# A change to a kernel

A Trainium2 kernel in raw Bass. Each change is traced through the code before it is run; then its result is given, and at the end why.

## The inputs

From the reference program:

~~~python
D_MODEL = 2048
BATCH = 1
SEQ = 256
DEPTH = 1
HEAD_DIM = 128
A_Q_HEADS = 8
A_KV_HEADS = 2
A_GROUP = A_Q_HEADS // A_KV_HEADS
A_HALF_WINDOW = 128
B_PATTERNS = ((128, 1), (512, 4), (2048, 16))
B_GROUPS = 3
B_HEADS_PER_GROUP = 4
B_HEADS = B_GROUPS * B_HEADS_PER_GROUP
B_HALF_SPAN = 64
N_BUCKETS = 32
MAX_DISTANCE = 1024
N_ATTN_HEADS = A_Q_HEADS + B_HEADS
PEER_HEADS = 8
PEER_NKEYS = 128
PEER_EXPERTS = PEER_NKEYS * PEER_NKEYS
PEER_QDIM = 256
PEER_TOPK = 16
PEER_TOKEN_BLOCK = 128
EPS = 1e-6
A_Q_W = A_Q_HEADS * HEAD_DIM
A_KV_W = A_KV_HEADS * HEAD_DIM
B_W = B_HEADS * HEAD_DIM
B_OUT_W = B_HEADS_PER_GROUP * HEAD_DIM
IN_WIDTH = A_Q_W + 2 * A_KV_W + 3 * B_W + 2 * D_MODEL
kernel_name = "hybrid_gated_swa_dilated_peer"
_drawn_inputs = setup_inputs
def setup_inputs(seed: int = 0) -> dict:
    key = jax.random.key(seed)
    ks = jax.random.split(key, 16)
    f32 = jnp.float32
    nrm = lambda k, shape, scale: jax.random.normal(k, shape, f32) * scale
    return {
        "x": nrm(ks[0], (BATCH, SEQ, D_MODEL), 1.0),
        "rel_bias": nrm(ks[1], (N_BUCKETS, N_ATTN_HEADS), 0.5),
        "norm_mix_g": 1.0 + nrm(ks[2], (DEPTH, D_MODEL), 0.01),
        "w_in": nrm(ks[3], (DEPTH, D_MODEL, IN_WIDTH), D_MODEL ** -0.5),
        "sink_a": nrm(ks[4], (DEPTH, A_Q_HEADS), 0.5),
        "w_oa": nrm(ks[5], (DEPTH, A_Q_W, D_MODEL), A_Q_W ** -0.5),
        "w_ob": nrm(ks[6], (DEPTH, B_OUT_W, D_MODEL), B_OUT_W ** -0.5),
        "w_out": nrm(ks[7], (DEPTH, D_MODEL, D_MODEL), D_MODEL ** -0.5),
        "norm_ffn_g": 1.0 + nrm(ks[8], (DEPTH, D_MODEL), 0.01),
        "peer_wq": nrm(ks[9], (DEPTH, D_MODEL, PEER_HEADS * PEER_QDIM), D_MODEL ** -0.5),
        "peer_keys": nrm(ks[10], (DEPTH, PEER_HEADS, 2, PEER_NKEYS, PEER_QDIM // 2), (PEER_QDIM // 2) ** -0.5),
        "peer_u": nrm(ks[11], (DEPTH, PEER_EXPERTS, D_MODEL), D_MODEL ** -0.5),
        "peer_v": nrm(ks[12], (DEPTH, PEER_EXPERTS, D_MODEL), PEER_HEADS ** -0.5),
        "norm_final_g": 1.0 + nrm(ks[13], (D_MODEL,), 0.01),
    }
def setup_inputs(seed=0):
    import zlib
    import numpy as np
    out = dict(_drawn_inputs(seed))
    spreads = {}
    factors = {'norm_mix_g': 6.396, 'sink_a': 8.0, 'norm_ffn_g': 22.984, 'norm_final_g': 30.776}
    for name, (base, spread) in spreads.items():
        noise = np.random.default_rng([zlib.crc32(name.encode()), seed]).standard_normal(out[name].shape)
        drawn = base * np.exp(spread * noise) if base else spread * noise
        out[name] = __import__('jax').numpy.asarray(drawn.astype(out[name].dtype))
    for name, factor in factors.items():
        out[name] = (out[name] * factor).astype(out[name].dtype)
    return out
~~~

## The kernel

This version passes the check below. Parts that the changes do not touch are left out, as marked.

~~~python
from contextlib import ExitStack
import numpy as np
import concourse.bass as bass
from concourse import mybir
F32 = mybir.dt.float32
F32R = mybir.dt.float32r
BF16 = mybir.dt.bfloat16
U32 = mybir.dt.uint32
ALU = mybir.AluOpType
ACT = mybir.ActivationFunctionType
AX = mybir.AxisListType
P = 128
T = 256
TT = T // P
D = 2048
KT = D // P
HD = 128
A_Q, A_KV = 8, 2
A_GROUP = A_Q // A_KV
B_G, B_S = 3, 4
B_H = B_G * B_S
HEADS = A_Q + B_H
B_PATTERNS = ((128, 1), (512, 4), (2048, 16))
N_BUCKETS, MAX_DISTANCE = 32, 1024
SCALE = HD ** -0.5
PH, NK, TOPK = 8, 128, 16
HC = 2 * PH
EPS = 1e-6
NEG = -1e30
LOWEST = -3.0e38
CW = 1024
RAW, LOS = 4, 2
BODY = 4
N_QK, N_V, N_GATE = A_Q + B_H + A_KV + B_H, A_KV + B_H, 2 * KT
CHUNKS = {"qk": 2 * N_QK, "v": 2 * N_V, "gate": 2 * N_GATE, "oa": KT, "ob": KT // 2,
          "out": 2 * KT, "pq": 2 * HC, "u": 2 * NK, "down": 2 * NK}
BLOCKS = {"qk": N_QK, "v": N_V, "gate": N_GATE, "oa": KT, "ob": KT, "out": KT, "pq": HC, "u": NK}
CHUNK0, BLOCK0 = {}, {}
# ... lines 39 to 43 left out
N_BIAS = 384
N_DELTA = 512
SLANT = 4
FLIP0 = CHUNKS["qk"] // BODY - HEADS // 2
N_ROWS = N_BUCKETS + 1 + B_G
def bias_rows():
    delta = np.arange(N_DELTA) - (T - 1)
    half = N_BUCKETS // 2
    exact = half // 2
    n = np.abs(delta)
    nf = np.maximum(n, 1).astype(np.float32)
    large = exact + (np.log(nf / np.float32(exact)) / np.float32(np.log(MAX_DISTANCE / exact))
                     * np.float32(half - exact)).astype(np.int32)
    bucket = np.where(delta > 0, half, 0) + np.where(n < exact, n, np.minimum(large, half - 1))
    rows = np.zeros((N_ROWS, N_DELTA), np.float32)
    rows[bucket, np.arange(N_DELTA)] = 1.0
    rows[N_BUCKETS] = np.where(n <= 128, 0.0, NEG)
    for g, (window, d) in enumerate(B_PATTERNS):
        inside = (delta % d == 0) & (n <= window // 2 // d * d)
        rows[N_BUCKETS + 1 + g] = np.where(inside, 0.0, NEG)
    return rows
def head_kinds():
    kinds = np.zeros((1 + B_G, HEADS), np.float32)
    kinds[0, :A_Q] = 1.0
    for g in range(B_G):
        kinds[1 + g, A_Q + g * B_S:A_Q + (g + 1) * B_S] = 1.0
    return kinds
UR = TT * PH + 1
U0 = UR + 2
J_KEPT = 2 * U0 - 1
PAIRS = T // 2
UG = U0 + PAIRS // BODY
TURN_BANKS = (2, 3, 4, 6, 7)
TURNS = len(TURN_BANKS)
ATT_PARTS = ((0, 4), (4, 8), (8, A_Q + B_S - 1), (A_Q + B_S - 1, A_Q + B_S))
class Steps:
    def __init__(self, eng, sem):
        self.eng, self.sem, self.base, self.n, self.it, self.per, self.first = eng, sem, 0, 0, None, 0, 0
    def loop(self, it, per, first=0):
        self.it, self.per, self.first, self.n = it, per, first, 0
    def end_loop(self, count):
        assert self.n == self.per, (self.n, self.per)
        self.base += self.per * count
        self.it, self.n = None, 0
    def did(self, ins):
        ins.then_inc(self.sem, 1)
        self.n += 1
        return ins
    def wait(self):
        at = self.base + self.n
        self.eng.wait_ge(self.sem, at if self.it is None else self.it * self.per + (at - self.first * self.per))
    def flat(self):
        self.base += self.n
        self.n = 0
def run(eng, body, name, *fs, steps=None, per=0, carried=(), carry=False):
    count = CHUNKS[name] // BODY
    def late(it, s):
        for f, lag in fs:
            if s >= lag or not (isinstance(it, int) and it == 0):
                f(it, s - lag)
    def first(it, s):
        carried_out(carried, s)
        late(it, s)
    body(name, 0, first)
    if steps:
        steps.flat()
    with eng.Fori(1, count) as it:
        if steps:
            steps.loop(it, per, 1)
        body(name, it, late)
    if steps:
        steps.end_loop(count - 1)
    left = [(f, lag, count) for f, lag in fs]
    if carry:
        return left
    for s in range(BODY):
        carried_out(left, s)
    if steps:
        steps.flat()
def carried_out(left, s):
    for f, lag, count in left:
        if s < lag:
            f(count, s - lag)
def build(nc, A, out):
    with ExitStack() as ctx:
        def sem(name):
            return ctx.enter_context(nc.semaphore(name))
        total = nc.sbuf_bytes_remaining // 32 * 32 - 32
        ctx.enter_context(nc.sbuf_tensor("slab", [P, total], mybir.dt.uint8))
        base = nc.sbuf_base - total
        KB = 1024
        RING, MOVE = base, base + 40 * KB
        ARENA = MOVE + 32 * KB
        MISC = ARENA + 128 * KB
        end = base + total
        def at(name, off, shape, dt=F32):
            return nc.alloc_sbuf_tensor_at(name, shape, dt, offset=off)
# ... lines 141 to 143 left out
        move = at("move", MOVE, [P, KT, 2 * T], F32R)
        misc = [MISC]
        def small(name, shape, dt=F32):
            n = int(np.prod(shape[1:])) * 4
            t = at(name, misc[0], shape, dt)
            misc[0] += -(-n // 32) * 32
            assert misc[0] <= end, name
            return t
        upper = [small(f"upper{i}", [P, T]) for i in range(2)]
        ident_at = misc[0]
        ident = small("ident", [P, P])
        ones = small("ones", [P, P])
        flip = small("flip", [P, P])
        g_mix = small("g_mix", [P, KT])
        g_ffn = small("g_ffn", [P, KT])
        sinks = small("sinks", [P, A_Q])
# ... lines 160 to 164 left out
        rstd_in = nc.alloc_sbuf_tensor_at("rstd_in", [P, T], F32, offset=one_at)
        one_i = small("one_i", [P, 2, P])
        one_j = [small(f"one_j{i}", [P, 2, P]) for i in range(2)]
        zero = nc.alloc_sbuf_tensor_at("zero", [P, 512], BF16, offset=ident_at)
        iota128 = nc.alloc_sbuf_tensor_at("iota128", [P, P], F32, offset=ident_at + 2 * P * 4)
        act_hi = [at(f"act_hi{i}", one_at + i * KB, [P, T], F32R) for i in range(2)]
        act_lo = [at(f"act_lo{i}", one_at + (2 + i) * KB, [P, T], F32R) for i in range(2)]
        qk = at("qk", ARENA, [P, N_QK, T])
        v_nat = at("v_nat", ARENA + 34 * KB, [P, TT, N_V, HD])
        gates = at("gates", ARENA + 48 * KB, [P, 2 * KT, T])
        bias = at("bias", ARENA + 80 * KB, [P, HEADS, N_BIAS])
        prob = at("prob", ARENA + 110 * KB, [P, 2, B_G, T])
# ... lines 177 to 180 left out
        x_t = at("x_t", ARENA + 48 * KB, [P, KT, T])
        x_sq = at("x_sq", ARENA + 64 * KB, [P, KT, T])
        rows_sb = at("rows_sb", ARENA + 116 * KB, [N_ROWS, N_DELTA])
        table_sb = at("table_sb", ARENA + 118 * KB, [N_ROWS, HEADS])
        line_sb = at("line_sb", ARENA + 110 * KB, [HEADS, N_DELTA])
        ssq = at("ssq", ARENA + 122 * KB, [P, T])
        ssq_b = at("ssq_b", ARENA + 126 * KB, [P, T])
        mean = at("mean", ARENA + 123 * KB, [P, T])
        rstd = at("rstd", ARENA + 124 * KB, [P, T])
        work = at("work", ARENA + 125 * KB, [P, T])
        hankel = at("hankel", ARENA + 48 * KB, [P, HEADS, N_BIAS])
        att = at("att", ARENA + 80 * KB, [P, A_Q + B_S, 2 * T], F32R)
        merged = [at(f"merged{i}", ARENA + (104 + i) * KB, [P, T]) for i in range(4)]
        x_again = at("x_again", ARENA, [P, KT, T])
# ... lines 195 to 223 left out
        ps = [ctx.enter_context(nc.psum_tensor(f"ps{i}", [P, 512], F32)) for i in range(8)]
        line_dram = nc.dram_tensor("line_scratch", [HEADS * N_DELTA], F32)
        x1_dram = nc.dram_tensor("x1_scratch", [P, TT * D], F32)
        small_in, g_in, const_in, x_in = sem("small_in"), sem("g_in"), sem("const_in"), [sem(f"x_in{q}") for q in range(4)]
        keys_in, x_again_in, bias_in = sem("keys_in"), sem("x_again_in"), sem("bias_in")
# ... lines 229 to 233 left out
        block_summed = sem("block_summed")
        dve_step = sem("dve_step")
        consts = sem("consts")
        settled = sem("settled")
        line_sum, line_ready, line_out = sem("line_sum"), sem("line_ready"), sem("line_out")
        bias_flipped, bias_ready = sem("bias_flipped"), sem("bias_ready")
        sq_ready, ssq_ready, ssq_sum = sem("sq_ready"), sem("ssq_ready"), sem("ssq_sum")
        inv_ready, root_ready = sem("inv_ready"), sem("root_ready")
        x_hi, halves_added = sem("x_hi"), sem("halves_added")
        norm_ready, norm_hi, move_ready = sem("norm_ready"), sem("norm_hi"), sem("move_ready")
# ... lines 244 to 258 left out
        iota_ready, found_turned, experts_ready = sem("iota_ready"), sem("found_turned"), sem("experts_ready")
# ... lines 260 to 268 left out
        def flat(ap):
            return ap.rearrange("p a t -> p (a t)")
        def pick1(t, i):
            return flat(t[:, bass.ds(i, 1), :])
        @block.sync
        def _(sp):
            def load(name, it, s, first=False):
                c = CHUNK0[name] + BODY * it + s
                if not first:
                    sp.wait_ge(lo_ready, c - RAW + 1)
                src = A["w_" + name][bass.ds(BODY * it + s, 1), :, :].rearrange("a p n -> p (a n)")
                sp.dma_start(raw[s][:], src).then_inc(raw_landed[s], 16)
            sp.dma_start(g_mix[:], A["g_mix"]).then_inc(g_in, 16)
            for q in range(4):
                sp.dma_start(x_t[:, 4 * q:4 * q + 4, :], A["x_t"][:, 4 * q:4 * q + 4, :]).then_inc(x_in[q], 16)
            load("qk", 0, 0, first=True)
            load("qk", 0, 1, first=True)
            sp.dma_start(rows_sb[:], A["bias_rows"]).then_inc(small_in, 16)
            sp.dma_start(table_sb[0:N_BUCKETS, :], A["rel_bias"]).then_inc(small_in, 16)
            sp.dma_start(table_sb[N_BUCKETS:N_ROWS, :], A["head_kinds"]).then_inc(small_in, 16)
            load("qk", 0, 2, first=True)
            load("qk", 0, 3, first=True)
            sp.dma_start(flip[:], A["flip"]).then_inc(const_in, 16)
            sp.dma_start(ident[:], A["ident"]).then_inc(const_in, 16)
            sp.dma_start(g_ffn[:], A["g_ffn"]).then_inc(const_in, 16)
            sp.dma_start(sinks[:], spread(A["sink_a"], A_Q)).then_inc(const_in, 16)
            sp.wait_ge(line_ready, 1)
            sp.dma_start(line_dram.ap().rearrange("(h m) -> h m", h=HEADS), line_sb[:]).then_inc(line_out, 16)
            for s in range(BODY):
                load("qk", 1, s)
            sp.wait_ge(line_out, 16)
            sp.wait_ge(move_ready, 4)
            sp.wait_ge(ssq_ready, 2)
            for n in range(HEADS // SLANT):
                sp.dma_start(hankel[:, n * SLANT:(n + 1) * SLANT, :], slant(line_dram, n * SLANT, SLANT)
                             ).then_inc(bias_in, 16)
                for s in range(BODY):
                    load("qk", n + 2, s)
            with sp.Fori(HEADS // SLANT + 2, CHUNKS["qk"] // BODY) as it:
                for s in range(BODY):
                    load("qk", it, s)
            for name in ("v", "gate", "oa", "ob"):
# ... lines 311 to 348 left out
            sp.wait_ge(y_out, 16 * 2 * TT)
        @block.gpsimd
        def _(pool):
            for q in range(4):
                part = x_t[:, 4 * q:4 * q + 4, :]
                pool.wait_ge(x_in[q], 16)
                nc.gpsimd.tensor_tensor(x_sq[:, 4 * q:4 * q + 4, :], part, part, ALU.mult).then_inc(sq_ready, 1)
            pool.wait_ge(block_summed, BLOCK0["v"] + 2)
            with pool.Fori(0, A_Q) as h:
                pool.wait_ge(scores_done, h + 1)
# ... lines 359 to 406 left out
        def _(a):
            def hi_of(cb, it, s):
                slot = s % RAW
                a.wait_ge(raw_landed[slot], it * 16 + (cb // 4 + s // 4) * 16 + 16)
                a.wait_ge(chunk_used, it * BODY + cb + s + 1)
                nc.scalar.copy(hi[slot][:], raw[slot][:]).then_inc(hi_ready, 1)
# ... lines 413 to 418 left out
            def body(name, it, after=None, used_by=None):
                c0, b0 = CHUNK0[name], BLOCK0[name]
                for s in range(BODY):
                    hi_of(c0, it, s + 2)
                    if name == "oa":
                        upper_of(it * 4 + b0 + s, s % 2, it * BODY + c0 + s + 1)
                    elif name == "ob":
                        for e in range(2):
                            upper_of(it * 8 + b0 + 2 * s + e, e, it * BODY + c0 + s + 1, bank=((s + 1) % 2) * 2 + e)
                    elif s % 2:
                        upper_of(it * 2 + b0 + s // 2, s // 2, it * BODY + c0 + s + 1,
                                 it * 2 + s // 2 - J_KEPT + 1 if used_by else None)
                    if after:
                        after(it, s)
            for ring in (vn_ready, score_ready, top_kept):
                a.sem_inc(ring, 2)
            a.sem_inc(o_ready, 1)
            a.wait_ge(g_in, 16)
            for k in range(KT):
                if k % 4 == 0:
                    a.wait_ge(x_in[k // 4], 16)
                if k == 8:
                    hi_of(0, 0, 0)
                nc.scalar.activation(move[:, k, 0:T], x_t[:, k, :], ACT.Copy, scale=g_mix[:, k:k + 1]).then_inc(x_hi, 1)
            hi_of(0, 0, 1)
            a.sem_inc(bias_ready, 2)
            def line_and_root(it, s):
                if s == 0:
                    a.wait_ge(line_sum, 1)
                    nc.scalar.copy(line_sb[:], ps[6][0:HEADS, :]).then_inc(line_ready, 1)
                if s == 2:
                    a.wait_ge(inv_ready, 1)
                    nc.scalar.activation(rstd_in[:], work[:], ACT.Sqrt).then_inc(root_ready, 1)
            def keep_bias(it, s):
                if s % 2:
                    h = (it - FLIP0) * 2 + s // 2
                    a.wait_ge(bias_flipped, h + 1)
                    nc.scalar.copy(pick1(bias, h), ps[6 + s // 2][:, 0:N_BIAS]).then_inc(bias_ready, 1)
            body("qk", 0, line_and_root)
            with a.Fori(1, FLIP0) as it:
                body("qk", it)
            with a.Fori(FLIP0, CHUNKS["qk"] // BODY) as it:
                body("qk", it, keep_bias)
            def keep_v(it, s):
                if s % 2:
                    n, e = it * 2 + s // 2, s // 2 % 2
                    a.wait_ge(vt_turned, n + 3)
                    nc.scalar.copy(v_nat[:, :, bass.ds(n, 1), :].rearrange("p t a d -> p t (a d)"),
                                   ps[6 + e][:, 0:T].rearrange("p (t d) -> p t d", t=TT)).then_inc(vn_ready, 1)
# ... lines 468 to 487 left out
                    def f(it, s):
                        if last and half == 1 and s < 3:
                            lo_, hi_ = ATT_PARTS[s]
                            if s == 0:
                                a.wait_ge(bias_used, 1)
                            nc.scalar.copy(att[:, lo_:hi_, 0:T], qk[:, lo_:hi_, :]).then_inc(att_hi, 1)
                        if half == 0 and s == 3:
                            a.wait_ge(max_ready, s4 + A_Q + 1)
                            for u in range(2):
                                nc.scalar.activation(prob[:, u, :, :], prob[:, u, :, :], ACT.Exp, bias=stat[:, u:u + 1],
                                                     accum_out=stat[:, 2 + u:3 + u]).then_inc(exp_done, 1)
                        if half == 1 and s == 2:
                            a.wait_ge(prob_turned, s4 + A_Q + 2)
                            for g in range(B_G):
                                nc.scalar.copy(prob_t[:, g, :, :], ps[2 + g][:].rearrange("p (k q) -> p k q", k=TT)
                                               ).then_inc(prob_copied, 1)
                        if half == 1 and s == 3:
                            a.wait_ge(pv_done, s4 + A_Q + 1)
                            nc.scalar.copy(pick1(qk, s4 + A_Q), ps[5][:, 0:T]).then_inc(o_ready, 1)
# ... lines 507 to 566 left out
            def gelu_of(j, e, dst):
                a.wait_ge(block_summed, j + BLOCK0["u"] + 3)
                nc.scalar.activation(dst, upper[e][:], ACT.Gelu).then_inc(act_ready, 1)
# ... lines 570 to 618 left out
        def _(v):
            me = Steps(v, dve_step)
            did, wait = me.did, me.wait
            def lo_of(cb, it, s):
                v.wait_ge(hi_ready, it * BODY + cb + s + 1)
                v.wait_ge(chunk_used, it * BODY + cb + s - LOS + 1 + RAW)
                nc.vector.tensor_tensor(lo[s % LOS][:], raw[s % RAW][:], hi[s % RAW][:].bitcast(F32), ALU.subtract
                                        ).then_inc(lo_ready, 1)
            def sum_of(b, bank, dst, up=None):
                v.wait_ge(upper_ready, b + 1)
                nc.vector.tensor_tensor(dst, ps[bank][:, 0:T], upper[bank if up is None else up][:], ALU.add
                                        ).then_inc(block_summed, 1)
            def normed_sum_of(b, bank, dst):
                v.wait_ge(upper_ready, b + 1)
                nc.vector.tensor_tensor(upper[bank][:], ps[bank][:, 0:T], upper[bank][:], ALU.add).then_inc(halves_added, 1)
                v.wait_ge(halves_added, b + 1)
                nc.vector.tensor_tensor(dst, upper[bank][:], rstd_in[:], ALU.mult).then_inc(block_summed, 1)
            def rsqrt_of(m, w, r, n):
                nc.vector.reciprocal(w, m).then_inc(inv_ready, 1)
                v.wait_ge(root_ready, n)
                for o, x0, x1_ in ((w, r, r), (w, w, m)):
                    did(nc.vector.tensor_tensor(o, x0, x1_, ALU.mult))
                    wait()
                did(nc.vector.tensor_scalar(w, w, -0.5, 1.5, ALU.mult, ALU.add))
                wait()
                did(nc.vector.tensor_tensor(r, r, w, ALU.mult))
                wait()
# ... lines 646 to 662 left out
            def settle():
                v.sem_inc(settled, 1)
            def body(name, it, after=None):
                for s in range(BODY):
                    lo_of(CHUNK0[name], it, s + 1)
                    if after:
                        after(it, s)
# ... lines 670 to 675 left out
            v.sem_inc(multiplied, 2)
            nc.vector.memset(ones[:], 1.0).then_inc(consts, 1)
            v.wait_ge(g_in, 16)
            for k in range(KT):
                v.wait_ge(x_hi, k + 1)
                ins = nc.vector.scalar_tensor_tensor(out=move[:, k, T:2 * T], in0=x_t[:, k, :], scalar=g_mix[:, k:k + 1],
                                                     in1=move[:, k, 0:T].bitcast(F32), op0=ALU.mult, op1=ALU.subtract)
                if k % 4 == 3:
                    ins.then_inc(move_ready, 1)
                if k == 7:
                    lo_of(0, 0, 0)
            def norm1(it, s):
                if s in (-3, -2):
                    half = s + 3
                    v.wait_ge(sq_ready, 2 * half + 2)
                    nc.vector.tensor_reduce((ssq, ssq_b)[half][:], x_sq[:, 8 * half:8 * half + 8, :].rearrange("p k t -> p t k"),
                                            AX.X, ALU.add).then_inc(ssq_ready, 1)
                if s == -1:
                    v.wait_ge(ssq_sum, 1)
                    did(nc.vector.tensor_scalar(mean[:], ps[5][:, 0:T], 1.0 / D, EPS, ALU.mult, ALU.add))
                    wait()
                    rsqrt_of(mean[:], work[:], rstd_in[:], 1)
            def keep_qk(it, s):
                if s % 2:
                    n = it * 2 + s // 2
                    normed_sum_of(n + BLOCK0["qk"], s // 2 % 2, pick1(qk, n))
            left = run(v, body, "qk", (keep_qk, 1), carried=[(norm1, 3, 0)], carry=True)
            v.wait_ge(const_in, 16 * 4)
            did(nc.vector.tensor_scalar(neg_sinks[:], sinks[:], -1.0, None, ALU.mult))
            me.flat()
            def keep_vt(it, s):
                if s % 2:
                    n, e = it * 2 + s // 2, s // 2 % 2
                    v.wait_ge(vt_turned, n + 1)
                    normed_sum_of(n + BLOCK0["v"], e, v_t[e][:])
            left = run(v, body, "v", (keep_vt, 1), carried=left, carry=True)
            def biased(h, g, u, bank, off):
                did(nc.vector.scalar_tensor_tensor(
                    out=prob[:, u, g, :], in0=ps[bank][:, u * T:(u + 1) * T], scalar=SCALE,
                    in1=flat(bias[:, bass.ds(h, 1), off:off + T]), op0=ALU.mult, op1=ALU.add))
            def keep_gate(it, s):
                if s % 2:
                    n = it * 2 + s // 2
                    normed_sum_of(n + BLOCK0["gate"], s // 2 % 2, pick1(gates, n))
# ... lines 720 to 722 left out
                for u in range(2):
                    nc.vector.tensor_scalar(prob[:, u, 0:w, :], prob[:, u, 0:w, :], stat[:, 6 + u:7 + u], None, ALU.mult
                                            ).then_inc(prob_ready, 1)
            v.wait_ge(bias_ready, HEADS + 2)
            def heads_a(h, s):
                if isinstance(h, int):
                    carried_out(left, s)
# ... lines 730 to 754 left out
                    def f(it, s):
                        if half == 0 and s < 3:
                            if s == 0:
                                v.wait_ge(scores_done, s4 + A_Q + 2)
                                v.wait_ge(prob_turned, s4 + A_Q + 1)
                            for u in range(2):
                                biased(s4 + (A_Q + s * B_S), s, u, 2 + s, P - u * P)
                            wait()
                            did(nc.vector.tensor_reduce(group_max[:, :, s], prob[:, :, s, :], AX.X, ALU.max))
                        if half == 0 and s == 2:
                            wait()
                            nc.vector.tensor_reduce(stat[:, 0:2], group_max[:], AX.X, ALU.max, negate=True
                                                    ).then_inc(max_ready, 1)
                            if last:
                                v.sem_inc(bias_used, 1)
                        if half == 1 and s == 0:
                            v.wait_ge(exp_done, s4 * 2 + 3 * A_Q + 2)
                            divided(s4, B_G)
                        keep_gate(it, s - 1)
                        if last and half == 1 and s > 0:
                            split_att(s - 1)
# ... lines 776 to 813 left out
                                            ALU.subtract).then_inc(merged_lo, 1)
            left = run(v, body, "ob", (gate_b, 1), (split_b, 2), carried=left, carry=True)
            nc.vector.memset(ssq[:], 0.0).then_inc(ssq_ready, 1)
            v.wait_ge(ssq_ready, 3)
            v.wait_ge(x_again_in, 16)
            def keep_x1(it, s):
                if s % 2:
                    n = it * 2 + s // 2
                    sum_of(n + BLOCK0["out"], s // 2 % 2, pick1(x1, n))
                    v.wait_ge(block_summed, n + BLOCK0["out"] + 3)
                    nc.vector.tensor_tensor(pick1(x1, n), pick1(x1, n), pick1(x_again, n), ALU.add).then_inc(x1_ready, 1)
# ... lines 825 to 873 left out
            def of_head(t, it):
                return t[:].rearrange("p t (h k) -> p (t h) k", k=TOPK)[:, bass.ds(it, 1), :].rearrange("p a k -> p (a k)")
# ... lines 876 to 1016 left out
                                                   op0=ALU.mult, op1=ALU.mult).then_inc(y_ready, 1)
        @block.tensor
        def _(pe):
            def products(slot, lslot, items):
                for n, (bank, col, m, first, last) in enumerate(items):
                    def high():
                        return nc.tensor.matmul(ps[bank][:], hi[slot][:, col:col + P], m, start=first, stop=last)
                    def low():
                        return nc.tensor.matmul(ps[bank][:, 0:T], lo[lslot][:, col:col + P], m[:, 0:T], start=False,
                                                stop=False, skip_group_check=True)
                    if last:
                        low()
                        ins = high()
                    else:
                        high()
                        ins = low()
                ins.then_inc(chunk_used, 1)
            def body(name, it, src=move, after=None, before=None):
                c0, b0 = CHUNK0[name], BLOCK0[name]
                for s in range(BODY):
                    if name == "oa":
                        b = it * 4 + (b0 + s)
                        items = [(s % 2, k * P, src[:, k, :], k == 0, k == 7) for k in range(8)]
                    elif name == "ob":
                        b = it * 8 + (b0 + 2 * s)
                        items = [((s + 1) % 2 * 2 + e, (4 * e + k) * P, src[:, A_Q + k, :], k == 0, k == 3) for e in range(2) for k in range(4)]
                    else:
                        b = it * 2 + (b0 + s // 2)
                        half = s % 2
                        items = [(s // 2, k * P, src[:, 8 * half + k, :], half == 0 and k == 0, half == 1 and k == 7)
                                 for k in range(8)]
                    if before:
                        before(it, s)
                    pe.wait_ge(lo_ready, it * BODY + (c0 + s + 1))
                    if name in ("oa", "ob") or s % 2 == 0:
                        pe.wait_ge(block_summed, b if name == "ob" else b + 1)
                    products(s % RAW, s % LOS, items)
                    if after:
                        after(it, s)
            def after_body(name, it, after):
                body(name, it, after=after)
# ... lines 1058 to 1060 left out
            pe.sem_inc(prob_turned, 1)
            pe.sem_inc(key_scores, 2)
            pe.sem_inc(gates_spread, 2)
            pe.wait_ge(consts, 1)
            pe.wait_ge(small_in, 16 * 3)
            nc.tensor.matmul(ps[6][0:HEADS, :], table_sb[:], rows_sb[:], start=True, stop=True).then_inc(line_sum, 1)
            def norm_there(first):
                def f(it, s):
                    if s < 2:
                        pe.wait_ge(move_ready, first + 2 * s + 2)
                return f
            def sum_squares(it, s):
                if s == 1:
                    for half in range(2):
                        pe.wait_ge(ssq_ready, half + 1)
                        ins = nc.tensor.matmul(ps[5][:, 0:T], ones[:], (ssq, ssq_b)[half][:], start=half == 0, stop=half == 1)
                    ins.then_inc(ssq_sum, 1)
            body("qk", 0, before=norm_there(0), after=sum_squares)
            with pe.Fori(1, FLIP0) as it:
                body("qk", it)
            def flip_bias(it, s):
                if s % 2 == 0:
                    h = (it - FLIP0) * 2 + s // 2
                    pe.wait_ge(bias_ready, h + 1)
                    nc.tensor.matmul(ps[6 + s // 2][:, 0:N_BIAS], flip[:], pick1(hankel, h), start=True, stop=True
                                     ).then_inc(bias_flipped, 1)
            pe.wait_ge(line_ready, 1)
            pe.wait_ge(const_in, 16 * 4)
            pe.wait_ge(bias_in, 16 * (HEADS // SLANT))
            with pe.Fori(FLIP0, CHUNKS["qk"] // BODY) as it:
                body("qk", it, after=flip_bias)
            def turn_v(it, s):
                if s % 2:
                    n, e = it * 2 + s // 2, s // 2 % 2
                    pe.wait_ge(block_summed, n + (BLOCK0["v"] + 3))
                    pe.wait_ge(vn_ready, n + 1)
                    for tt in range(TT):
                        ins = nc.tensor.transpose(ps[6 + e][:, tt * P:(tt + 1) * P], v_t[e][:, tt * P:(tt + 1) * P], ident[:])
                    ins.then_inc(vt_turned, 1)
            pe.wait_ge(bias_ready, HEADS + 2)
            left = run(pe, after_body, "v", (turn_v, 2), carry=True)
            def scores(n, q, k, banks):
                pe.wait_ge(q_staged, n + 1)
                for g in range(q):
                    for u in range(2):
                        ins = nc.tensor.matmul(ps[banks + g][:, u * T:(u + 1) * T], q_now[:, g, u * P:(u + 1) * P], k(g),
                                               start=True, stop=True)
                ins.then_inc(scores_done, 1)
# ... lines 1109 to 1125 left out
                def heads_a(it, s):
                    carried_out(carried, s)
                    if s == 1:
                        turn_p(h, 1, 3)
# ... lines 1130 to 1153 left out
            def merged_there(it, s):
                if s < 2:
                    pe.wait_ge(merged_lo, (s + 1) * KT // 2 + 4)
# ... lines 1157 to 1182 left out
            def pq_body(name, it, after):
                body(name, it, after=after, before=pq_there if isinstance(it, int) else None)
# ... lines 1185 to 1242 left out
def spread(ap, n):
    return bass.AP(ap.tensor, 0, [[0, P], [1, n]])
def slant(line, h, n):
    return bass.AP(line, h * N_DELTA, [[1, P], [N_DELTA, n], [1, N_BIAS]])
def columns(w, order=None):
    k, n = w.shape
    b = w.reshape(k // P, P, n // P, P).transpose(2, 1, 0, 3)
    if order is not None:
        b = b[order]
    b = b.reshape(b.shape[0], P, k)
    if k > CW:
        b = b.reshape(b.shape[0], P, k // CW, CW).transpose(0, 2, 1, 3)
    elif k < CW:
        b = b.reshape(b.shape[0] * k // CW, CW // k, P, k).transpose(0, 2, 1, 3)
    return np.ascontiguousarray(b.reshape(-1, P, CW))
def kernel(**inputs):
# ... lines 1259 to 1265 left out
    x_t = np.ascontiguousarray(f["x"][0].reshape(T, KT, P).transpose(2, 1, 0))
    arrays = {
        "x_t": x_t,
        "g_mix": np.ascontiguousarray(f["norm_mix_g"][0].reshape(KT, P).T),
        "g_ffn": np.ascontiguousarray(f["norm_ffn_g"][0].reshape(KT, P).T),
        "g_final": f["norm_final_g"],
        "ident": np.eye(P, dtype=np.float32),
        "flip": np.ascontiguousarray(np.eye(P, dtype=np.float32)[::-1]),
        "bias_rows": bias_rows(),
        "head_kinds": head_kinds(),
        "rel_bias": f["rel_bias"],
# ... lines 1277 to 1289 left out
    aps = {k: nc.dram_tensor(k, a.shape, F32, kind="ExternalInput").ap() for k, a in arrays.items()}
    out = nc.dram_tensor("out", [T, D], F32, kind="ExternalOutput").ap()
# ... lines 1292 to 1295 left out
~~~

## The check

Each version is built for the chip and then run in the instruction-level simulator with its race detector on. The run must end, and the outputs must be finite and agree with the reference within bounds. A version can fail by a data race, a semaphore race, a deadlock, NaN or inf, wrong values, a read of memory that it has not written, or a refusal by the build. The simulator fills memory that was never written with NaN and refuses most reads of bytes that still belong to an earlier tile.

## Change 1, to the kernel above

~~~diff
--- before.py
+++ after.py
@@ -44,7 +44,6 @@
 N_BIAS = 384
 N_DELTA = 512
 SLANT = 4
-FLIP0 = CHUNKS["qk"] // BODY - HEADS // 2
 N_ROWS = N_BUCKETS + 1 + B_G
 def bias_rows():
     delta = np.arange(N_DELTA) - (T - 1)
@@ -61,7 +60,7 @@
     for g, (window, d) in enumerate(B_PATTERNS):
         inside = (delta % d == 0) & (n <= window // 2 // d * d)
         rows[N_BUCKETS + 1 + g] = np.where(inside, 0.0, NEG)
-    return rows
+    return np.ascontiguousarray(rows[:, ::-1])
 def head_kinds():
     kinds = np.zeros((1 + B_G, HEADS), np.float32)
     kinds[0, :A_Q] = 1.0
@@ -75,6 +74,7 @@
 UG = U0 + PAIRS // BODY
 TURN_BANKS = (2, 3, 4, 6, 7)
 TURNS = len(TURN_BANKS)
+BARE = 3
 ATT_PARTS = ((0, 4), (4, 8), (8, A_Q + B_S - 1), (A_Q + B_S - 1, A_Q + B_S))
 class Steps:
     def __init__(self, eng, sem):
@@ -95,7 +95,7 @@
     def flat(self):
         self.base += self.n
         self.n = 0
-def run(eng, body, name, *fs, steps=None, per=0, carried=(), carry=False):
+def run(eng, body, name, *fs, steps=None, per=0, carried=(), carry=False, peel=1):
     count = CHUNKS[name] // BODY
     def late(it, s):
         for f, lag in fs:
@@ -105,14 +105,16 @@
         carried_out(carried, s)
         late(it, s)
     body(name, 0, first)
+    for it in range(1, peel):
+        body(name, it, late)
     if steps:
         steps.flat()
-    with eng.Fori(1, count) as it:
+    with eng.Fori(peel, count) as it:
         if steps:
-            steps.loop(it, per, 1)
+            steps.loop(it, per, peel)
         body(name, it, late)
     if steps:
-        steps.end_loop(count - 1)
+        steps.end_loop(count - peel)
     left = [(f, lag, count) for f, lag in fs]
     if carry:
         return left
@@ -153,7 +155,6 @@
         ident_at = misc[0]
         ident = small("ident", [P, P])
         ones = small("ones", [P, P])
-        flip = small("flip", [P, P])
         g_mix = small("g_mix", [P, KT])
         g_ffn = small("g_ffn", [P, KT])
         sinks = small("sinks", [P, A_Q])
@@ -184,11 +185,9 @@
         table_sb = at("table_sb", ARENA + 118 * KB, [N_ROWS, HEADS])
         line_sb = at("line_sb", ARENA + 110 * KB, [HEADS, N_DELTA])
         ssq = at("ssq", ARENA + 122 * KB, [P, T])
-        ssq_b = at("ssq_b", ARENA + 126 * KB, [P, T])
         mean = at("mean", ARENA + 123 * KB, [P, T])
         rstd = at("rstd", ARENA + 124 * KB, [P, T])
         work = at("work", ARENA + 125 * KB, [P, T])
-        hankel = at("hankel", ARENA + 48 * KB, [P, HEADS, N_BIAS])
         att = at("att", ARENA + 80 * KB, [P, A_Q + B_S, 2 * T], F32R)
         merged = [at(f"merged{i}", ARENA + (104 + i) * KB, [P, T]) for i in range(4)]
         x_again = at("x_again", ARENA, [P, KT, T])
@@ -236,7 +235,7 @@
         consts = sem("consts")
         settled = sem("settled")
         line_sum, line_ready, line_out = sem("line_sum"), sem("line_ready"), sem("line_out")
-        bias_flipped, bias_ready = sem("bias_flipped"), sem("bias_ready")
+        rescaled = sem("rescaled")
         sq_ready, ssq_ready, ssq_sum = sem("sq_ready"), sem("ssq_ready"), sem("ssq_sum")
         inv_ready, root_ready = sem("inv_ready"), sem("root_ready")
         x_hi, halves_added = sem("x_hi"), sem("halves_added")
@@ -278,33 +277,36 @@
                     sp.wait_ge(lo_ready, c - RAW + 1)
                 src = A["w_" + name][bass.ds(BODY * it + s, 1), :, :].rearrange("a p n -> p (a n)")
                 sp.dma_start(raw[s][:], src).then_inc(raw_landed[s], 16)
+            def load_x(q):
+                sp.dma_start(x_t[:, 4 * q:4 * q + 4, :], A["x_t"][:, 4 * q:4 * q + 4, :]).then_inc(x_in[q], 16)
             sp.dma_start(g_mix[:], A["g_mix"]).then_inc(g_in, 16)
-            for q in range(4):
-                sp.dma_start(x_t[:, 4 * q:4 * q + 4, :], A["x_t"][:, 4 * q:4 * q + 4, :]).then_inc(x_in[q], 16)
+            load_x(0)
             load("qk", 0, 0, first=True)
+            load_x(1)
+            load_x(2)
             load("qk", 0, 1, first=True)
+            load_x(3)
+            load("qk", 0, 2, first=True)
+            load("qk", 0, 3, first=True)
             sp.dma_start(rows_sb[:], A["bias_rows"]).then_inc(small_in, 16)
             sp.dma_start(table_sb[0:N_BUCKETS, :], A["rel_bias"]).then_inc(small_in, 16)
             sp.dma_start(table_sb[N_BUCKETS:N_ROWS, :], A["head_kinds"]).then_inc(small_in, 16)
-            load("qk", 0, 2, first=True)
-            load("qk", 0, 3, first=True)
-            sp.dma_start(flip[:], A["flip"]).then_inc(const_in, 16)
             sp.dma_start(ident[:], A["ident"]).then_inc(const_in, 16)
             sp.dma_start(g_ffn[:], A["g_ffn"]).then_inc(const_in, 16)
             sp.dma_start(sinks[:], spread(A["sink_a"], A_Q)).then_inc(const_in, 16)
+            for s in range(BODY):
+                load("qk", 1, s)
             sp.wait_ge(line_ready, 1)
             sp.dma_start(line_dram.ap().rearrange("(h m) -> h m", h=HEADS), line_sb[:]).then_inc(line_out, 16)
             for s in range(BODY):
-                load("qk", 1, s)
+                load("qk", 2, s)
             sp.wait_ge(line_out, 16)
-            sp.wait_ge(move_ready, 4)
-            sp.wait_ge(ssq_ready, 2)
             for n in range(HEADS // SLANT):
-                sp.dma_start(hankel[:, n * SLANT:(n + 1) * SLANT, :], slant(line_dram, n * SLANT, SLANT)
+                sp.dma_start(bias[:, n * SLANT:(n + 1) * SLANT, :], slant(line_dram, n * SLANT, SLANT)
                              ).then_inc(bias_in, 16)
                 for s in range(BODY):
-                    load("qk", n + 2, s)
-            with sp.Fori(HEADS // SLANT + 2, CHUNKS["qk"] // BODY) as it:
+                    load("qk", n + 3, s)
+            with sp.Fori(HEADS // SLANT + 3, CHUNKS["qk"] // BODY) as it:
                 for s in range(BODY):
                     load("qk", it, s)
             for name in ("v", "gate", "oa", "ob"):
@@ -349,10 +351,7 @@
             sp.wait_ge(y_out, 16 * 2 * TT)
         @block.gpsimd
         def _(pool):
-            for q in range(4):
-                part = x_t[:, 4 * q:4 * q + 4, :]
-                pool.wait_ge(x_in[q], 16)
-                nc.gpsimd.tensor_tensor(x_sq[:, 4 * q:4 * q + 4, :], part, part, ALU.mult).then_inc(sq_ready, 1)
+            pool.wait_ge(rescaled, 1)
             pool.wait_ge(block_summed, BLOCK0["v"] + 2)
             with pool.Fori(0, A_Q) as h:
                 pool.wait_ge(scores_done, h + 1)
@@ -433,32 +432,30 @@
             for ring in (vn_ready, score_ready, top_kept):
                 a.sem_inc(ring, 2)
             a.sem_inc(o_ready, 1)
+            nc.scalar.preload_act_table(ACT.Sqrt)
             a.wait_ge(g_in, 16)
             for k in range(KT):
                 if k % 4 == 0:
                     a.wait_ge(x_in[k // 4], 16)
-                if k == 8:
-                    hi_of(0, 0, 0)
+                if k in (4, 8):
+                    hi_of(0, 0, k // 4 - 1)
                 nc.scalar.activation(move[:, k, 0:T], x_t[:, k, :], ACT.Copy, scale=g_mix[:, k:k + 1]).then_inc(x_hi, 1)
-            hi_of(0, 0, 1)
-            a.sem_inc(bias_ready, 2)
+            def square_x(it, s):
+                if s < 2:
+                    for q in (2 * s, 2 * s + 1):
+                        part = slice(4 * q, 4 * q + 4)
+                        nc.scalar.activation(x_sq[:, part, :], x_t[:, part, :], ACT.Square).then_inc(sq_ready, 1)
             def line_and_root(it, s):
-                if s == 0:
+                if s == 1:
                     a.wait_ge(line_sum, 1)
                     nc.scalar.copy(line_sb[:], ps[6][0:HEADS, :]).then_inc(line_ready, 1)
-                if s == 2:
+                if s == 3:
                     a.wait_ge(inv_ready, 1)
                     nc.scalar.activation(rstd_in[:], work[:], ACT.Sqrt).then_inc(root_ready, 1)
-            def keep_bias(it, s):
-                if s % 2:
-                    h = (it - FLIP0) * 2 + s // 2
-                    a.wait_ge(bias_flipped, h + 1)
-                    nc.scalar.copy(pick1(bias, h), ps[6 + s // 2][:, 0:N_BIAS]).then_inc(bias_ready, 1)
-            body("qk", 0, line_and_root)
-            with a.Fori(1, FLIP0) as it:
+            body("qk", 0, square_x)
+            body("qk", 1, line_and_root)
+            with a.Fori(2, CHUNKS["qk"] // BODY) as it:
                 body("qk", it)
-            with a.Fori(FLIP0, CHUNKS["qk"] // BODY) as it:
-                body("qk", it, keep_bias)
             def keep_v(it, s):
                 if s % 2:
                     n, e = it * 2 + s // 2, s // 2 % 2
@@ -676,31 +673,53 @@
             v.sem_inc(multiplied, 2)
             nc.vector.memset(ones[:], 1.0).then_inc(consts, 1)
             v.wait_ge(g_in, 16)
-            for k in range(KT):
+            def x_lo(k):
                 v.wait_ge(x_hi, k + 1)
                 ins = nc.vector.scalar_tensor_tensor(out=move[:, k, T:2 * T], in0=x_t[:, k, :], scalar=g_mix[:, k:k + 1],
                                                      in1=move[:, k, 0:T].bitcast(F32), op0=ALU.mult, op1=ALU.subtract)
                 if k % 4 == 3:
                     ins.then_inc(move_ready, 1)
-                if k == 7:
-                    lo_of(0, 0, 0)
-            def norm1(it, s):
-                if s in (-3, -2):
-                    half = s + 3
-                    v.wait_ge(sq_ready, 2 * half + 2)
-                    nc.vector.tensor_reduce((ssq, ssq_b)[half][:], x_sq[:, 8 * half:8 * half + 8, :].rearrange("p k t -> p t k"),
-                                            AX.X, ALU.add).then_inc(ssq_ready, 1)
-                if s == -1:
-                    v.wait_ge(ssq_sum, 1)
-                    did(nc.vector.tensor_scalar(mean[:], ps[5][:, 0:T], 1.0 / D, EPS, ALU.mult, ALU.add))
-                    wait()
-                    rsqrt_of(mean[:], work[:], rstd_in[:], 1)
+            for k in range(4):
+                x_lo(k)
+            lo_of(0, 0, 0)
+            for k in range(4, 8):
+                x_lo(k)
+            def rest_of_x(it, s):
+                if not isinstance(it, int) or it:
+                    return
+                if s == 0:
+                    for k in range(8, KT):
+                        x_lo(k)
+                if s == 2:
+                    for q in range(2):
+                        v.wait_ge(sq_ready, 2 * q + 2)
+                        did(nc.vector.tensor_tensor(x_sq[:, 8 * q:8 * q + 4, :], x_sq[:, 8 * q:8 * q + 4, :],
+                                                    x_sq[:, 8 * q + 4:8 * q + 8, :], ALU.add))
+                if s == 3:
+                    wait()
+                    did(nc.vector.tensor_tensor(x_sq[:, 0:4, :], x_sq[:, 0:4, :], x_sq[:, 8:12, :], ALU.add))
+                    wait()
+                    nc.vector.tensor_tensor(x_sq[:, 0:2, :], x_sq[:, 0:2, :], x_sq[:, 2:4, :], ALU.add).then_inc(ssq_ready, 1)
+            def norm1():
+                v.wait_ge(ssq_sum, 1)
+                did(nc.vector.tensor_scalar(mean[:], ps[5][:, 0:T], 1.0 / D, EPS, ALU.mult, ALU.add))
+                wait()
+                rsqrt_of(mean[:], work[:], rstd_in[:], 1)
+                v.wait_ge(block_summed, BARE + 2)
+                nc.vector.tensor_tensor(qk[:, 0:BARE, :], qk[:, 0:BARE, :],
+                                        rstd_in[:].unsqueeze(1).to_broadcast([P, BARE, T]), ALU.mult).then_inc(rescaled, 1)
+                v.sem_inc(halves_added, BARE)
             def keep_qk(it, s):
                 if s % 2:
                     n = it * 2 + s // 2
-                    normed_sum_of(n + BLOCK0["qk"], s // 2 % 2, pick1(qk, n))
-            left = run(v, body, "qk", (keep_qk, 1), carried=[(norm1, 3, 0)], carry=True)
-            v.wait_ge(const_in, 16 * 4)
+                    if isinstance(n, int) and n < BARE:
+                        sum_of(n + BLOCK0["qk"], s // 2 % 2, pick1(qk, n))
+                    else:
+                        normed_sum_of(n + BLOCK0["qk"], s // 2 % 2, pick1(qk, n))
+                if s == 2 and isinstance(it, int) and it == 1:
+                    norm1()
+            left = run(v, body, "qk", (rest_of_x, 0), (keep_qk, 1), carry=True, peel=2)
+            v.wait_ge(const_in, 16 * 3)
             did(nc.vector.tensor_scalar(neg_sinks[:], sinks[:], -1.0, None, ALU.mult))
             me.flat()
             def keep_vt(it, s):
@@ -710,9 +729,10 @@
                     normed_sum_of(n + BLOCK0["v"], e, v_t[e][:])
             left = run(v, body, "v", (keep_vt, 1), carried=left, carry=True)
             def biased(h, g, u, bank, off):
+                rows = bias[:, bass.ds(h, 1), N_BIAS - off - T:N_BIAS - off]
                 did(nc.vector.scalar_tensor_tensor(
-                    out=prob[:, u, g, :], in0=ps[bank][:, u * T:(u + 1) * T], scalar=SCALE,
-                    in1=flat(bias[:, bass.ds(h, 1), off:off + T]), op0=ALU.mult, op1=ALU.add))
+                    out=prob[:, u, g, ::-1], in0=ps[bank][:, u * T:(u + 1) * T][:, ::-1], scalar=SCALE,
+                    in1=flat(rows), op0=ALU.mult, op1=ALU.add))
             def keep_gate(it, s):
                 if s % 2:
                     n = it * 2 + s // 2
@@ -723,7 +743,7 @@
                 for u in range(2):
                     nc.vector.tensor_scalar(prob[:, u, 0:w, :], prob[:, u, 0:w, :], stat[:, 6 + u:7 + u], None, ALU.mult
                                             ).then_inc(prob_ready, 1)
-            v.wait_ge(bias_ready, HEADS + 2)
+            v.wait_ge(bias_in, 16 * (HEADS // SLANT))
             def heads_a(h, s):
                 if isinstance(h, int):
                     carried_out(left, s)
@@ -814,7 +834,7 @@
                                             ALU.subtract).then_inc(merged_lo, 1)
             left = run(v, body, "ob", (gate_b, 1), (split_b, 2), carried=left, carry=True)
             nc.vector.memset(ssq[:], 0.0).then_inc(ssq_ready, 1)
-            v.wait_ge(ssq_ready, 3)
+            v.wait_ge(ssq_ready, 2)
             v.wait_ge(x_again_in, 16)
             def keep_x1(it, s):
                 if s % 2:
@@ -1017,8 +1037,10 @@
                                                    op0=ALU.mult, op1=ALU.mult).then_inc(y_ready, 1)
         @block.tensor
         def _(pe):
-            def products(slot, lslot, items):
+            def products(slot, lslot, items, there=None):
                 for n, (bank, col, m, first, last) in enumerate(items):
+                    if there:
+                        there(n)
                     def high():
                         return nc.tensor.matmul(ps[bank][:], hi[slot][:, col:col + P], m, start=first, stop=last)
                     def low():
@@ -1031,7 +1053,7 @@
                         high()
                         ins = low()
                 ins.then_inc(chunk_used, 1)
-            def body(name, it, src=move, after=None, before=None):
+            def body(name, it, src=move, after=None, before=None, there=None):
                 c0, b0 = CHUNK0[name], BLOCK0[name]
                 for s in range(BODY):
                     if name == "oa":
@@ -1050,7 +1072,7 @@
                     pe.wait_ge(lo_ready, it * BODY + (c0 + s + 1))
                     if name in ("oa", "ob") or s % 2 == 0:
                         pe.wait_ge(block_summed, b if name == "ob" else b + 1)
-                    products(s % RAW, s % LOS, items)
+                    products(s % RAW, s % LOS, items, there(s) if there else None)
                     if after:
                         after(it, s)
             def after_body(name, it, after):
@@ -1061,34 +1083,32 @@
             pe.sem_inc(prob_turned, 1)
             pe.sem_inc(key_scores, 2)
             pe.sem_inc(gates_spread, 2)
-            pe.wait_ge(consts, 1)
-            pe.wait_ge(small_in, 16 * 3)
-            nc.tensor.matmul(ps[6][0:HEADS, :], table_sb[:], rows_sb[:], start=True, stop=True).then_inc(line_sum, 1)
             def norm_there(first):
                 def f(it, s):
                     if s < 2:
                         pe.wait_ge(move_ready, first + 2 * s + 2)
                 return f
-            def sum_squares(it, s):
-                if s == 1:
+            def x_there(s):
+                def f(n):
+                    if s < 2 and n % 4 == 0:
+                        pe.wait_ge(move_ready, 2 * s + n // 4 + 1)
+                return f
+            def line_and_squares(it, s):
+                if s == 0:
+                    pe.wait_ge(small_in, 16 * 3)
+                    nc.tensor.matmul(ps[6][0:HEADS, :], table_sb[:], rows_sb[:], start=True, stop=True).then_inc(line_sum, 1)
+                if s == 2:
+                    pe.wait_ge(consts, 1)
+                    pe.wait_ge(ssq_ready, 1)
                     for half in range(2):
-                        pe.wait_ge(ssq_ready, half + 1)
-                        ins = nc.tensor.matmul(ps[5][:, 0:T], ones[:], (ssq, ssq_b)[half][:], start=half == 0, stop=half == 1)
+                        ins = nc.tensor.matmul(ps[5][:, 0:T], ones[:], x_sq[:, half, :], start=half == 0, stop=half == 1)
                     ins.then_inc(ssq_sum, 1)
-            body("qk", 0, before=norm_there(0), after=sum_squares)
-            with pe.Fori(1, FLIP0) as it:
+            body("qk", 0, there=x_there)
+            body("qk", 1, after=line_and_squares)
+            with pe.Fori(2, CHUNKS["qk"] // BODY) as it:
                 body("qk", it)
-            def flip_bias(it, s):
-                if s % 2 == 0:
-                    h = (it - FLIP0) * 2 + s // 2
-                    pe.wait_ge(bias_ready, h + 1)
-                    nc.tensor.matmul(ps[6 + s // 2][:, 0:N_BIAS], flip[:], pick1(hankel, h), start=True, stop=True
-                                     ).then_inc(bias_flipped, 1)
             pe.wait_ge(line_ready, 1)
-            pe.wait_ge(const_in, 16 * 4)
-            pe.wait_ge(bias_in, 16 * (HEADS // SLANT))
-            with pe.Fori(FLIP0, CHUNKS["qk"] // BODY) as it:
-                body("qk", it, after=flip_bias)
+            pe.wait_ge(const_in, 16 * 3)
             def turn_v(it, s):
                 if s % 2:
                     n, e = it * 2 + s // 2, s // 2 % 2
@@ -1097,7 +1117,6 @@
                     for tt in range(TT):
                         ins = nc.tensor.transpose(ps[6 + e][:, tt * P:(tt + 1) * P], v_t[e][:, tt * P:(tt + 1) * P], ident[:])
                     ins.then_inc(vt_turned, 1)
-            pe.wait_ge(bias_ready, HEADS + 2)
             left = run(pe, after_body, "v", (turn_v, 2), carry=True)
             def scores(n, q, k, banks):
                 pe.wait_ge(q_staged, n + 1)
@@ -1243,7 +1262,7 @@
 def spread(ap, n):
     return bass.AP(ap.tensor, 0, [[0, P], [1, n]])
 def slant(line, h, n):
-    return bass.AP(line, h * N_DELTA, [[1, P], [N_DELTA, n], [1, N_BIAS]])
+    return bass.AP(line, h * N_DELTA + 1, [[1, P], [N_DELTA, n], [1, N_BIAS]])
 def columns(w, order=None):
     k, n = w.shape
     b = w.reshape(k // P, P, n // P, P).transpose(2, 1, 0, 3)
@@ -1270,7 +1289,6 @@
         "g_ffn": np.ascontiguousarray(f["norm_ffn_g"][0].reshape(KT, P).T),
         "g_final": f["norm_final_g"],
         "ident": np.eye(P, dtype=np.float32),
-        "flip": np.ascontiguousarray(np.eye(P, dtype=np.float32)[::-1]),
         "bias_rows": bias_rows(),
         "head_kinds": head_kinds(),
         "rel_bias": f["rel_bias"],
~~~

### Trace

1. The diff in order.
- `FLIP0` goes; `bias_rows` returns its columns reversed; `BARE = 3` is added.
- `run` gains `peel`, which unrolls the first iterations.
- `flip` leaves the `small` area (512 bytes per partition). `ssq_b` and `hankel` go. `rescaled` replaces `bias_flipped` and `bias_ready`.
- SP: loads are reordered, `const_in` has three DMAs, `slant` DMAs go straight into `bias`, and waits on `move_ready` and `ssq_ready` go.
- Pool: squares go, and a wait on `rescaled` comes.
- ACT: a table preload, `square_x`, `line_and_root` in iteration 1, no `keep_bias`.
- DVE: `x_lo`, `rest_of_x`, `norm1`, bare sums of blocks 0 to 2, reversed operands in `biased`, and `ssq_ready` wait 2.
- PE: `there` waits inside `products`, line and sum matmuls in iteration 1 (banks 6 and 5), no flips.
- `slant` starts one element later; the `flip` input goes.

2. Bias values. Formerly the value at partition p, column c was `line[127-p+c]`, and key t with `off` read `line[127-p+off+t]`. Now the new line at m is the old one at 511-m, and `slant` gives `bias[p,c]` = old `line[510-p-c]`. `rows` starts at column 384-off-256 = 128-off, so its element j is old `line[382-p+off-j]`. The output is reversed, so j = 255-t, giving `line[127-p+off+t]`. These are equal. For off = 128 the columns are 0:256, for off = 0 they are 128:384. The largest DRAM index in a row is 1+127+383 = 511, inside 512.

3. Can the direct bias DMA hit live bytes? `bias` is 20*384*4 = 30 KiB at ARENA+80, so 80 to 110. `x_t` is 48 to 64, `x_sq` 64 to 80, `line_sb` starts at 110. The removed waits guarded `hankel` over `x_t` and `x_sq`. SP waits `line_out` 16 before reading the DRAM line, and DVE waits `bias_in` 80, the full total of five DMAs. Closed. The negative step lies along the free dimension, a form the Trainium skill admits for VectorE access patterns.

4. SP coverage of qk: 68 chunks, 17 iterations. Iterations 0, 1, 2, then n+3 = 3 to 7, then `Fori(8, 17)`. Nothing is skipped.

5. The x split. `move_ready` rises at k = 3, 7, 11, 15. PE chunk 0 waits 1 at n=0 and 2 at n=4; chunk 1 waits 3 and 4. Items use k = 8*half+n, so each read is covered. DVE reaches `lo_of` of chunk 2 only after chunk 0, which needs `move_ready` 2 and `lo_ready` 1, both already given. No cycle.

6. Squares. ACT writes parts 0,1 at s=0 and 2,3 at s=1. DVE at s=2 waits `sq_ready` 2, then 4, folds 4:8 into 0:4 and 12:16 into 8:12. After `wait()` it folds 8:12 into 0:4, waits, then folds 2:4 into 0:2. The two matmuls take slices 0 and 1, so all sixteen are summed. `consts` is waited before `ones` is read. Closed by `pe.wait_ge(ssq_ready, 1)`.

7. Does iteration 1 deadlock? PE issues the line matmul after chunk 4; ACT copies it at s=1, after `hi_of` of chunk 7. SP has issued all of iteration 1's loads before `line_ready`, so chunk 7 is loaded. DVE reaches `norm1` at s=3, after `lo_of` of chunk 8. PE has the inputs for chunk 6 and then the sum: block 1 is summed at DVE s=0. DVE then waits for the root, which ACT gives at s=3 after chunk 7's upper; `lo_ready` 8 was given at DVE s=2. No cycle.

8. Bare blocks. `keep_qk(0,1)` is n=0, `keep_qk(1,-1)` is n=1, `keep_qk(1,1)` is n=2; all are below 3. `keep_qk(1,2)` runs `norm1`. The loop starts at it=2 with n=3, normed. `halves_added` gets 3, then one more, and block 3 waits 4. `block_summed` BARE+2 = 5 matches the offset in `BLOCK0["v"] + 2`. Pool waits `rescaled`. Closed.

9. `ssq_ready` now totals one at the first norm, plus the memset, which makes 2 and matches the changed wait. Left-out users of that semaphore cannot be judged. Bank 6 is reused by `turn_v` after `pe.wait_ge(line_ready, 1)`, and the flips that needed `bias_ready` are gone.

10. What shared the bytes of `flip`? `ident_at = misc[0]`, then `ident` at +0 (128*4 = 512), `ones` at +512, `flip` at +1024 to +1536. The unchanged `iota128 = nc.alloc_sbuf_tensor_at("iota128", [P, P], F32, offset=ident_at + 2 * P * 4)` sits at +1024 to +1536: exactly the old `flip`. `zero` takes +0 to +1024, the other two. With `flip` removed, the bump pointer gives +1024 to `g_mix` (64), +1088 to `g_ffn` (64), +1152 to `sinks` (32), and +1184 to the first left-out tensor. `iota128` now overlays them all, with 352 bytes still to go.

11. Does it reach `one_i`? The left-out lines 160 to 164 evidently hold `neg_sinks`, `stat`, `group_max` and the definition of `one_at`. The printed uses of the first three need about 32 bytes each: 8 sinks, indices up to 7 in `stat`, and 2*3 maxima. That brings the pointer to about +1280. Unless an unseen tensor fills 256 bytes more, `one_i` and `rstd_in` at `one_at` begin inside `iota128`. The exact size cannot be formed from printed lines.

12. Consequence. `iota128` is a source for the one-hot tiles of the expert phase, by its name and `iota_ready`; `one_i` is one of those tiles. If they overlap, writing the first half of `one_i` changes the tail of the iota that the next compare reads. The synchronization was written for separate buffers, so nothing needed to order that write and read. The Trainium skill's VectorE page warns that a same-engine read after write is not safe without a semaphore. An earlier iota write could likewise meet unfinished reads of `g_ffn`, `stat` or `rstd_in`. If accidental waits do order everything, the iota may still be corrupted, and its next read is then likely refused in the simulator, with wrong values on a chip. The writer lines are left out, so which case occurs is not certain.

13. Weighing. Bias arithmetic, startup ordering and semaphore counts close. The aliasing in step 10 is certain as an address fact, and its harm is likely but depends on left-out lines. The first report is most likely an unordered access between `iota128` and a neighbour, ahead of wrong values. The forecast is a data race.

Verdict before the run: it fails with a data race (chance of passing: 17 in 100).

### Result

The version failed with a data race.

~~~text
RaceCondition: Single-core race (core 0)
WRITE(gate_t_70) without proper synchronization with prior op WRITE(iota128_76) which is Pool instruction #96, but this WRITE is only synchronized with Pool instructions through #94.
Prior Instruction I-921 :  PL Iota wait:S[found_turned]>=3 out=[dt.float32@iota128_76_set:[[128, 128], [1, 128]]] pattern=[[1, 128]] base=0 channel_multiplier=0  update:S[iota_ready]++1
Current Instruction I-2066 : ACT TensorCopy wait:S[found_turned]>=3 out=[dt.float32@gate_t_70_set:[[256, 128], [1, 256]]] in=[dt.float32@ps4_set:[[512, 128], [1, 256]]]  update:S[experts_ready]++1
~~~

## Trying a fix

Step 10 found it: the Pool iota, instruction #96, writes `iota128` over bytes that `small` now hands to other tensors, of which `gate_t` is evidently one; the ACT copy is ordered only through #94. `iota128` must own its 512 bytes; `zero` remains inside `ident` and `ones`.

~~~diff
--- before.py
+++ after.py
@@ -156,4 +156,5 @@
         ident = small("ident", [P, P])
         ones = small("ones", [P, P])
+        iota128 = small("iota128", [P, P])
         g_mix = small("g_mix", [P, KT])
         g_ffn = small("g_ffn", [P, KT])
@@ -168,5 +169,4 @@
         one_j = [small(f"one_j{i}", [P, 2, P]) for i in range(2)]
         zero = nc.alloc_sbuf_tensor_at("zero", [P, 512], BF16, offset=ident_at)
-        iota128 = nc.alloc_sbuf_tensor_at("iota128", [P, P], F32, offset=ident_at + 2 * P * 4)
         act_hi = [at(f"act_hi{i}", one_at + i * KB, [P, T], F32R) for i in range(2)]
         act_lo = [at(f"act_lo{i}", one_at + (2 + i) * KB, [P, T], F32R) for i in range(2)]
~~~

`small` places `iota128` at `ident_at` + 1024, its old address, and moves every later small tensor back to its offset from the kernel that passed. The space total equals that kernel's, so the assertion on `end` holds. No semaphore count changes. The remaining risk is a fault hidden behind the race, such as wrong bias values or a left-out count; steps 2 and 6 to 9 argue against most of these. Chance of passing: 90 in 100.

The patched version passed the check.

The run confirms that separate bytes for `iota128` end the reported race. It does not show `gate_t`'s address: "evidently one" rests on a left-out allocation. The patched version was not run on a chip. The patch cures the fault and adds no wait; it gives up the 512 bytes that dropping `flip` freed. "must own" is too strong: before the change `iota128` shared them with `flip`. Padding after `ones` would also do.

## Why change 1 failed

The rule, which the message applies, is that two accesses to the same bytes, at least one of them a write, need an ordering between them. Before the change the iota's only printed neighbour on its bytes was `flip`, whose printed uses, the load and the qk flips, come long before the expert phase; the tensors after it began past the range.

A chip would likely be harmed too (not run; the reads of both tensors are in left-out lines): the Trainium skill's architecture page says engines run independently and unsynced access to the same memory is a real hazard. The shared bytes hold only one of the two tensors' data in either order.

The trace in hindsight. Step 10 decided it: `iota128` sits "exactly the old `flip`", and the recount holds (512 + 512 = 1024; 1184 to 1536 leaves 352).

Step 11 rested on left-out lines: "evidently hold `neg_sinks`, `stat`, `group_max`" likely omits `gate_t`, 1024 bytes wide. Five named tensors (`rstd_in`, `one_i`, two `one_j`, `zero`) fit numbers 71 to 75, so `gate_t_70` was likely created just before them in those lines. If it is a `small` tensor, `one_i`, which is allocated after it, starts at +2208 or beyond, clear of the iota, so the doubt about `one_i` likely falls; step 11 allowed for such an unseen tensor. The definition of `one_at` is not printed and may come before `gate_t`, so whether `rstd_in` reached the iota stays open. Step 12 looked first to the `one_i` pair; the reported one is two writes, Pool against ACT.

The pass of the patched version, with only the later small tensors moved off the iota's bytes, settles the bias, startup and `ssq_ready` doubts for the simulator.

To carry over. When a change deletes, adds or resizes a tensor in a bump-allocated area, recompute every fixed-offset tensor placed over that area, and check which tensors that shifted now share its bytes and what orders their accesses.
